# A change to a kernel

A Trainium2 kernel in Tile. Each change is traced through the code before it is run; then its result is given, and at the end why.

## The inputs

From the reference program:

~~~python
D_MODEL = 1024
BATCH = 1
SEQ = 512
DEPTH = 1
N_MEM = 256
GDN_HEADS = 8
GDN_DK = 128
GDN_DV = 128
GDN_KW = GDN_HEADS * GDN_DK
GDN_VW = GDN_HEADS * GDN_DV
SHORT_CONV = 4
CHUNK = 64
CONV_CH = D_MODEL
CONV_WIDTH = 31
XATTN_HEADS = 4
XATTN_HD = D_MODEL // XATTN_HEADS
D_FF = 2816
QKV_W = 2 * GDN_KW + GDN_VW
IN_SIZES = (QKV_W, GDN_VW, GDN_HEADS, GDN_HEADS, 2 * CONV_CH, 2 * D_MODEL)
IN_WIDTH = QKV_W + GDN_VW + 2 * GDN_HEADS + 2 * CONV_CH + 2 * D_MODEL
DN_ALPHA = (2 * DEPTH) ** 0.25
DN_BETA = (8 * DEPTH) ** -0.25
LN_EPS = 1e-5
RMS_EPS = 1e-6
_first_inputs = first_inputs
_narrow_inputs = first_inputs
HEAD_DIM = 64
RET_HEADS = 8
NSA_HEADS = 8
NSA_KV_HEADS = 2
NSA_GROUP = NSA_HEADS // NSA_KV_HEADS
D_RET = RET_HEADS * HEAD_DIM
D_NSA = NSA_HEADS * HEAD_DIM
D_MIX = D_RET + D_NSA
D_KV = NSA_KV_HEADS * HEAD_DIM
N_BRANCH = 3
RET_CHUNK = 128
ROPE_THETA = 10000.0
CMP_BLOCK = 32
CMP_STRIDE = 16
CMP_HIDDEN = 256
SLC_BLOCK = 64
SLC_TOPK = 16
EPS = 1e-6
def setup_inputs(seed=0):
    out = dict(first_inputs(seed))
    for name, value in second_inputs(seed + 1).items():
        if name != "x":
            out[name + "_2"] = value
    for name, value in third_inputs(seed + 2).items():
        if name != "x":
            out[name + "_3"] = value
    return out
def setup_inputs(seed=0):
    import zlib
    import numpy as np
    out = dict(_drawn_inputs(seed))
    spreads = {}
    factors = {'b_gate_3': 8.0}
    for name, (base, spread) in spreads.items():
        noise = np.random.default_rng([zlib.crc32(name.encode()), seed]).standard_normal(out[name].shape)
        drawn = base * np.exp(spread * noise) if base else spread * noise
        out[name] = __import__('jax').numpy.asarray(drawn.astype(out[name].dtype))
    for name, factor in factors.items():
        out[name] = (out[name] * factor).astype(out[name].dtype)
    return out
~~~

## The kernel

This version passes the check below. Parts that the changes do not touch are left out, as marked.

~~~python
import math
from contextlib import ExitStack
import numpy as np
import concourse.bass as bass
import concourse.tile as tile
from concourse import mybir
from concourse._compat import with_exitstack
FT = mybir.dt.float32
FR = mybir.dt.float32r
AF = mybir.ActivationFunctionType
OP = mybir.AluOpType
AX = mybir.AxisListType
PSUM = bass.MemoryType.PSUM
DRAM = bass.MemoryType.DRAM
T = 512
D = 1024
FF = 2816
ALPHA = 2.0 ** 0.25
# ... lines 19 to 24 stand in the diff
    j = np.arange(128)[None, :]
    m = np.zeros((12, 128, 128), f32)
    m[0] = p == j
    m[1] = p <= j
# ... lines 29 to 44 left out
    rope = np.concatenate([c, c, -s, s], 1).reshape(4, 128, 128).transpose(1, 0, 2)
# ... lines 46 to 49 left out
    cr, sr, cc, sc = (np.asarray(v, f32) for v in (np.cos(ar), np.sin(ar), np.cos(ac), np.sin(ac)))
# ... lines 51 to 61 left out
    cneg = np.where(valid > 0, 0.0, NEG).astype(f32)
# ... lines 63 to 72 left out
class Act:
    def __init__(self, make, per=2):
        self.make, self.per, self.tiles = make, per, {}
    def pair(self, i):
        if i not in self.tiles:
            self.tiles[i] = (self.make(), self.make())
        return self.tiles[i]
    def hi(self, k):
        return self.pair(k // self.per)[0][:, k % self.per]
# ... lines 82 to 88 stand in the diff
    def nm(x):
# ... lines 90 to 115 stand in the diff
        PE.matmul(o, lhsT, rhs, start=start, stop=stop)
    def mm3(o, lh, rh, start, stop):
        pe_ns[0] += 650.0
        PE.matmul(o, lh[1], rh[0], start=start, stop=False)
        PE.matmul(o, lh[0], rh[1], start=False, stop=False)
        PE.matmul(o, lh[0], rh[0], start=False, stop=stop)
    def run(*gens):
        for g in gens:
            for _ in g:
                pass
    def seq(*gens):
        for g in gens:
            yield from g
    def interleave(*weighted):
        live = [[g, w, 0.0] for g, w in weighted]
        while live:
            it = min(live, key=lambda e: e[2] / e[1])
            before = pe_ns[0]
            try:
                next(it[0])
            except StopIteration:
                live.remove(it)
# ... lines 138 to 147 stand in the diff
    def columns(rows):
        r = t1()
        V.memset(r, 0.0)
        at = 0
        for key, src in rows:
            n, w = src.shape
# ... lines 154 to 158 left out
        c = cpool.tile([128, 128], FT, name=nm("cols"))
        A.copy(c, p[:, :128])
        for key, src in rows:
# ... lines 162 to 167 left out
        S.dma_start(t, bass.AP(tensor=ap.tensor, offset=ap.offset, ap=[[0, 128], [1, n]]))
        return t
    def wide_row(name):
        t = slot(FT, (128, D))
        ap = a[name]
        S.dma_start(t, bass.AP(tensor=ap.tensor, offset=ap.offset, ap=[[0, 128], [1, D]]))
        return t
# ... lines 175 to 193 stand in the diff
        for kk in range(2):
            p = tbank()
            for j in range(4):
                PE.transpose(p[:, j], x[:, (4 * kk + j) * 128:(4 * kk + j + 1) * 128], ident)
# ... lines 198 to 201 left out
    def inv_sqrt(o, x, scale, eps, n):
        V.tensor_scalar(o, x, scale, eps, OP.mult, OP.add)
        G.tensor_tensor(o, o, nhalf[:, :n], OP.pow)
    def layer_norm_rows(y, g, b):
        st = tiny((128, 2, 6))
        for i in range(2):
            V.bn_stats(st[:, i], y[:, i * 512:(i + 1) * 512])
        mv = tiny((128, 2))
        V.bn_aggr(mv, st)
        r = tiny((128, 1))
# ... lines 212 to 222 stand in the diff
                h, l = wload(src, k0, kn, c0 + f * 128, n * 128)
                for i in range(n):
                    for k in range(kn):
                        cs = slice(i * 128, (i + 1) * 128)
                        mm3(ps[i], (h[:, k, cs], l[:, k, cs]), (act.hi(k0 + k), act.lo(k0 + k)),
                            k0 + k == 0, k0 + k == nk - 1)
                yield
            for i in range(n):
                consume(f + i, ps[i])
            f += n
            yield
    def token_proj(src, c0, cn, act, nk, consume, tail=0):
        ps = [bank() for _ in range(4)]
        per = max(1, min(nk, 1024 // cn))
        chunks = [(k0, min(per, nk - k0)) for k0 in range(0, nk, per)]
        held = []
# ... lines 239 to 244 left out
        for i, (k0, kn) in enumerate(chunks):
# ... lines 246 to 249 left out
            for tt in range(4):
                part(tt, k0, kn, h, l)
            yield
        for tt in range(4):
            for w in held:
# ... lines 255 to 261 stand in the diff
            y = slot(FT, (128, D))
            S.dma_start(y, rows[tt])
            ys.append(y)
        return ys
# ... lines 266 to 272 stand in the diff
        def first(tt, p):
            V.scalar_tensor_tensor(ys[tt][:, :512], ys[tt][:, :512], alpha, p, OP.mult, OP.add)
        def second(tt, p):
            y = ys[tt]
            V.scalar_tensor_tensor(y[:, 512:], y[:, 512:], alpha, p, OP.mult, OP.add)
            if norm is not None:
# ... lines 279 to 289 left out
        yield from token_proj(src, 0, 512, act, nk, first)
        yield from token_proj(src, 512, 512, act, nk, second, tail=3)
    def rms_rows(y):
        junk = slot(FT, (128, D))
        ss = tiny((128, 1))
        A.activation(junk, y, AF.Square, accum_out=ss)
# ... lines 296 to 302 stand in the diff
            ps = []
            for w, c0 in ((wg, gc), (wu, uc)):
                pp = [bank(), bank()]
                ps.append(pp)
                for kh in range(2):
                    hi, lo = wload(w, 4 * kh, 4, c0 + fp * 128, 256)
# ... lines 309 to 314 left out
            for f in range(2):
                sg = t2()
                A.activation(sg, ps[0][f], AF.Silu)
                V.scalar_tensor_tensor(sg, sg, scale, ps[1][f], OP.mult, OP.mult)
                split(sg, h.hi(fp + f), h.lo(fp + f), G)
# ... lines 320 to 326 stand in the diff
        def part(c0):
            def consume(tt, p):
                y = ys[tt][:, c0:c0 + 512]
                V.scalar_tensor_tensor(y, y, ALPHA, p, OP.mult, OP.add)
# ... lines 331 to 341 stand in the diff
            y = slot(FT, (128, D))
            S.dma_start(y, xr[tt * 128:(tt + 1) * 128])
            to_act(y, act, tt)
            x_dram.setdefault("x", []).append(xr[tt * 128:(tt + 1) * 128])
            yield
    KC = {}
    def setup_columns():
# ... lines 349 to 365 left out
        c = cpool.tile([128, 4], FT, name="c4")
        A.copy(c, p[:, :4])
        for i, key in enumerate(("qn2", "ksn", "kwn", "kcn2")):
            cols[key] = c[:, i:i + 1]
        yield
    def tap31(j, c):
# ... lines 372 to 382 stand in the diff
                h, l = wload(w, 0, 8, base + c * 128, 128)
                for k in range(8):
# ... lines 385 to 404 stand in the diff
                p = tbank()
                for j in range(4):
                    c = 4 * kk + j
                    PE.transpose(p[:, j], cv["out"][c // 2][:, c % 2, tt * 128:(tt + 1) * 128], ident)
                A.copy(y[:, kk * 512:(kk + 1) * 512].rearrange("p (j d) -> p j d", j=4), p)
# ... lines 410 to 428 left out
    gd = {}
    def gdn_gates():
        w = dram_w("w_in")
        act = acts["b1_1"]
        dtb, alog = bcast_row("gdn_dt_bias", 8), bcast_row("gdn_a_log", 8)
        h, l = wload(w, 0, 8, 4096, 16)
# ... lines 435 to 441 stand in the diff
            PE.transpose(pt[:, tt, :16], ab[:16, tt * 128:(tt + 1) * 128], ident[:16, :16])
        small = cpool.tile([128, 12, 32], FT, name="gsmall")
        def sm(i):
            return small[:, i].rearrange("p (c h) -> p c h", c=4)
        A.activation(sm(0), pt[:, :, 8:16], AF.Sigmoid)
        V.tensor_tensor(sm(1), pt[:, :, 0:8], dtb[:, None, :].to_broadcast([128, 4, 8]), OP.add)
# ... lines 448 to 472 left out
        A.activation(small[:, 8], small[:, 8], AF.Exp)
        A.activation(small[:, 9], pc[:, 32:64], AF.Exp)
        gd.update(beta=sm(0), gc=sm(5), egc=sm(6), negc=sm(7), kd=sm(8), egl=sm(9))
# ... lines 476 to 493 stand in the diff
            A.activation(x, p, AF.Copy, scale=tap(3))
# ... lines 495 to 556 stand in the diff
            G.tensor_tensor(C, mt, b4(lev[i]), OP.mult)
# ... lines 558 to 575 stand in the diff
                yield
# ... lines 577 to 585 stand in the diff
                A.activation(o[:, c], p[:, 1], AF.Copy, scale=gd["egc"][:, c, h:h + 1])
# ... lines 587 to 598 stand in the diff
            if c < 3:
                Sn = t1()
                if c:
                    V.scalar_tensor_tensor(Sn, Sx, gd["egl"][:, c, h:h + 1], p[:, 1], OP.mult, OP.add)
# ... lines 603 to 610 left out
        s_ = t2((128, 4, 128))
        A.activation(s_, o, AF.Square)
        r = tiny((128, 4))
# ... lines 614 to 619 stand in the diff
            mm3(pz, (hw[:, k], lw[:, k]), (act.hi(k), act.lo(k)), k == 0, k == 7)
# ... lines 621 to 672 stand in the diff
    def mem_kv():
        w = dram_w("w_xkv")
        mem = a["mem"].rearrange("o t d -> (o t) d")
        act = Act(lambda: slot(FR, (128, 4, 256)), 4)
        for tt in range(2):
            y = slot(FT, (128, D))
# ... lines 679 to 697 left out
        for hf in range(2):
            ps = [bank(), bank()]
# ... lines 700 to 711 left out
    def soft(ps, P_, gate=None):
        m = tiny((128, 1))
        V.reduce_max(m, ps, axis=AX.X, negate=True)
        s_ = tiny((128, 1))
        A.activation(P_, ps, AF.Exp, bias=m, scale=1.0, accum_out=s_)
# ... lines 717 to 721 left out
    def cross_attention():
# ... lines 723 to 727 left out
        def consume(f, p):
# ... lines 729 to 731 left out
        def head(h):
            po = [bank(), bank()]
            for tt in range(4):
# ... lines 735 to 738 left out
                P_ = t2()
# ... lines 740 to 756 left out
    n2 = {}
    W2 = {"rq": 0, "rk": 512, "rv": 1024, "rg": 1536, "nq": 2048, "ng": 2560, "ck": 3072, "cv": 3200, "sk": 3328,
          "gl": 3840}
    def head_rms(p, nh):
        s_ = t2((128, 8, 64))
# ... lines 762 to 766 left out
    def nsa_keys():
# ... lines 768 to 771 left out
        def consume(tt, p):
# ... lines 773 to 786 left out
    def nsa_queries():
        w = dram_w("w_in_2")
        act = acts["b1_4"]
        n2["q"] = [slot(FT) for _ in range(2)]
        def consume(tt, p):
            pv = p.rearrange("p (h d) -> p h d", h=8)
            r = head_rms(pv, 8)
            q = t2((128, 8, 64))
            V.tensor_tensor(q, pv, r[:, :, None].to_broadcast([128, 8, 64]), OP.mult)
            V.tensor_scalar(q, q, 0.125, None, OP.mult)
            pt = tbank()
            for j in range(4):
                PE.transpose(pt[:, j], q[:, 2 * j:2 * j + 2].rearrange("p u d -> p (u d)"), ident)
            for j in range(2):
                A.activation(n2["q"][j][:, :, tt * 128:(tt + 1) * 128], pt[:, 2 * j:2 * j + 2], AF.Copy,
                             scale=cols["qn2"])
        yield from token_proj(w, W2["nq"], 512, act, 8, consume)
    def nsa_gates():
        w = dram_w("w_in_2")
        act = acts["b1_4"]
        h, l = wload(w, 0, 8, W2["gl"], 24)
        p = bank()
        for k in range(8):
            mm3(p[:24], (h[:, k], l[:, k]), (act.hi(k), act.lo(k)), k == 0, k == 7)
        s_ = t2()
        A.activation(s_[:24], p[:24], AF.Sigmoid, bias=cols["bg2"][:24])
        pt = tbank()
        for tt in range(4):
            PE.transpose(pt[:, tt, :24], s_[:24, tt * 128:(tt + 1) * 128], ident[:24, :24])
        g = cpool.tile([128, 4, 24], FT, name="nsag")
        A.copy(g, pt[:, :, :24])
        n2["gate"] = g
        yield
    def compress():
# ... lines 821 to 824 left out
        raw = []
        def consume(f, p):
# ... lines 827 to 831 left out
        for i, nmx in enumerate(("k", "v")):
# ... lines 833 to 843 left out
            for g in range(2):
                p = bank()
                mm(p, dup[:, g], raw[i])
                for par in range(2):
                    ps_ = slice(par * 64, (par + 1) * 64)
                    src = p[ps_, par:par + 1]
# ... lines 850 to 875 left out
            if nmx == "k":
                s_ = t2()
# ... lines 878 to 890 left out
            else:
                vc = cpool.tile([64, 64], FT, name="vc")
                A.copy(vc, p[:64, :64])
                n2["vc"] = vc
            yield
        cm = slot(FT, (128, 2, 4, 2, 64))
        S.dma_start(cm, a["k_cmp"])
# ... lines 898 to 904 stand in the diff
            nk = (tt + 1) * 128
            for hp in range(2):
                h = 2 * j + hp
                hs = slice(hp * 64, (hp + 1) * 64)
                p = tbank((128, T))
                mm(p[:, :64], q[hs, ts_], n2["kc"][hs])
                P_ = t1()
# ... lines 912 to 914 left out
                s_ = tiny((128, 1))
# ... lines 916 to 926 left out
                for b in range(2):
# ... lines 928 to 930 left out
                    P_ = t2()
# ... lines 932 to 943 left out
        V.tensor_mul(u, po, n2["ng"][j // 2][:, j % 2])
        split(u, n2["act"].hi(4 + j), n2["act"].lo(4 + j))
        yield
    def ret_qk(key, c0):
        w = dram_w("w_in_2")
        act = acts["b1_4"]
        n2[key] = [slot(FT) for _ in range(2)]
        def consume(tt, p):
            pv = p.rearrange("p (h u d) -> p h u d", h=8, u=2)
            o, s_ = t2((128, 8, 2, 32)), t2((128, 8, 2, 32))
# ... lines 954 to 966 left out
    def ret_v():
        w = dram_w("w_in_2")
        n2["rv"] = [slot(FT) for _ in range(2)]
        def consume(tt, p):
            A.copy(n2["rv"][tt // 2][:, tt % 2], p)
        yield from token_proj(w, W2["rv"], 512, acts["b1_4"], 8, consume)
    def silu_proj(key, c0):
        w = dram_w("w_in_2")
        tiles = []
        n2[key] = tiles
        def consume(f, p):
            if f % 2 == 0:
                tiles.append(slot(FT))
# ... lines 980 to 986 stand in the diff
            hs = slice(hp * 64, (hp + 1) * 64)
            dec = t2()
            S.dma_start(dec, a["k_decay"][h])
            for st in range(4):
                n = T - st * 128
                p = tbank((128, T))
                mm(p[:, :n], k[hs, st * 128:(st + 1) * 128], q[hs, st * 128:])
                at = t2()
# ... lines 995 to 997 left out
        of = t2()
# ... lines 999 to 1004 left out
        on = t2((128, 8, 64))
# ... lines 1006 to 1015 left out
    n3 = {}
    def na_qk(key, c0, scale):
        tiles = []
        n3[key] = tiles
        def consume(f, p):
            if f % 2 == 0:
                tiles.append(slot(FT))
            A.activation(tiles[f // 2][:, f % 2], p, AF.Copy, scale=scale)
        yield from feature_proj(dram_w("w_in_3"), c0, 4, acts["b2"], 8, consume)
    def na_v():
        n3["v"] = [slot(FT) for _ in range(2)]
        def consume(tt, p):
            A.copy(n3["v"][tt // 2][:, tt % 2], p)
        yield from token_proj(dram_w("w_in_3"), 1024, 512, acts["b2"], 8, consume)
    def rpb_tables():
        scr = dpool.tile([120, 64, 128], FT, name="rpbscr")
        z = t1()
        V.memset(z, 0.0)
        S.dma_start(z[:120, 48:79], a["na_rpb_3"].rearrange("o h r c -> (o h r) c"))
        S.dma_start(scr, z[:120, None, :].to_broadcast([120, 64, 128]))
        win = cpool.tile([128, 64], FT, name="win")
# ... lines 1037 to 1043 stand in the diff
            hs = slice(hp * 64, (hp + 1) * 64)
            tab = slot(FT, (128, 14, 64))
            scr = n3["scr"]
            for hf in range(2):
                src = scr[h * 15:h * 15 + 1, 0:1, 0:1]
                S.dma_start(tab[hf * 64:(hf + 1) * 64],
# ... lines 1050 to 1052 left out
            for tt in range(4):
# ... lines 1054 to 1056 left out
                P_ = t2()
# ... lines 1058 to 1060 left out
                s_ = tiny((128, 1))
# ... lines 1062 to 1076 left out
    def mla_latents():
# ... lines 1078 to 1083 left out
        def consume(tt, p):
            ts_ = slice(tt * 128, (tt + 1) * 128)
            s_ = t2()
# ... lines 1087 to 1106 left out
    def rope32(o, x, tt, nh):
# ... lines 1108 to 1110 left out
        s_ = t2((128, 8, 2, 2, 8))
# ... lines 1112 to 1117 left out
    def mla_up():
# ... lines 1119 to 1128 left out
        for tt in range(4):
# ... lines 1130 to 1155 left out
            G.tensor_copy(kr[:, :, 64:], n3["kpe"][:, tt][:, None, :].to_broadcast([128, 8, 32]))
            for i in range(2):
                p = tbank()
                for j in range(4):
                    PE.transpose(p[:96, j], kr[:, 4 * i + j], ident)
                for j in range(2):
# ... lines 1162 to 1168 stand in the diff
            q, k = n3["mq"][j][:96, hp], n3["mk"][j][:96, hp]
            for tt in range(4):
                ts_ = slice(tt * 128, (tt + 1) * 128)
                p = tbank((128, T))
                mm(p, q[:, ts_], k)
                P_ = t2()
                soft(p, P_)
                yield
                p = tbank()
                for kt in range(4):
                    PE.transpose(p[:, kt], P_[:, kt * 128:(kt + 1) * 128], ident)
                pt = t2((128, 4, 128))
                A.copy(pt, p)
                for kt in range(4):
                    mm(po[hs, ts_], n3["mv"][kt // 2][:, kt % 2, h], pt[:, kt], kt == 0, kt == 3)
# ... lines 1184 to 1245 stand in the diff
    "w_mix_out", "ln2_g", "ln2_b", "w_xq", "w_xkv", "w_xo", "ln3_g", "ln3_b", "ffn2_wg", "ffn2_wu", "ffn2_wd", "ln4_g",
    "ln4_b", "norm_w_2", "w_in_2", "ret_norm_w_2", "q_norm_w_2", "k_norm_cmp_2", "k_norm_slc_2", "k_norm_win_2",
    "cmp_pos_k_2", "cmp_w1_k_2", "cmp_w2_k_2", "cmp_pos_v_2", "cmp_w1_v_2", "cmp_w2_v_2", "b_gate_2", "w_out_2",
    "w_in_3", "b_gate_3", "na_rpb_3", "mla_q_norm_3", "mla_w_uq_3", "mla_kv_norm_3", "mla_w_ukv_3", "w_branch_na_3",
    "w_branch_mla_3", "w_out_3", "ln1_g_3", "ln1_b_3", "w_ffn_in_3", "w_ffn_out_3", "ln2_g_3", "ln2_b_3",
# ... lines 1251 to 1266 left out
~~~

## The check

Each version is built for the chip and then run in the instruction-level simulator with its race detector on. The run must end, and the outputs must be finite and agree with the reference within bounds. A version can fail by a data race, a semaphore race, a deadlock, NaN or inf, wrong values, a read of memory that it has not written, or a refusal by the build. The simulator fills memory that was never written with NaN and refuses most reads of bytes that still belong to an earlier tile. Tile gives a tile its slot at its first write; tiles of one tag take their slots in the order in which the code first writes them, while other ready work may be reordered; a deadlock over slots is found when the kernel is built.

## Change 1, to the kernel above

~~~diff
--- before.py
+++ after.py
@@ -19,6 +19,8 @@
 LN_EPS = 1e-5
 RMS_EPS = 1e-6
 NEG = -1e30
+MARKS = None
+CONV_LATER = 0
 def shape_constants():
     f32 = np.float32
     p = np.arange(128)[:, None]
@@ -82,7 +84,7 @@
     def lo(self, k):
         return self.pair(k // self.per)[1][:, k % self.per]
 @with_exitstack
-def kernel_body(ctx: ExitStack, tc: tile.TileContext, a: dict, out: bass.AP, upto=99, manual=False):
+def kernel_body(ctx: ExitStack, tc: tile.TileContext, a: dict, out: bass.AP, upto=99):
     nc = tc.nc
     V, A, G, PE, S = nc.vector, nc.scalar, nc.gpsimd, nc.tensor, nc.sync
     n_names = [0]
@@ -90,26 +92,45 @@
         n_names[0] += 1
         return f"{x}{n_names[0]}"
     cpool = ctx.enter_context(tc.tile_pool(name="cpool", bufs=1))
-    spool = ctx.enter_context(tc.tile_pool(name="spool", bufs=30))
-    wpool = ctx.enter_context(tc.tile_pool(name="wpool", bufs=3))
-    tpool = ctx.enter_context(tc.tile_pool(name="tpool", bufs=10))
+    xpool = ctx.enter_context(tc.tile_pool(name="xpool", bufs=8))
     ypool = ctx.enter_context(tc.tile_pool(name="ypool", bufs=10))
-    psum = ctx.enter_context(tc.tile_pool(name="psum", bufs=5, space=PSUM))
     dpool = ctx.enter_context(tc.tile_pool(name="dpool", bufs=1, space=DRAM))
-    if manual:
-        ctx.enter_context(tc.manual_schedule())
-    def slot(dt=FR, shape=(128, 2, T)):
-        return spool.tile(list(shape), dt, tag="s", name=nm("s"))
+    now = {}
+    class phase:
+        def __init__(self, banks, work, lo=None):
+            self.banks, self.work, self.lo = banks, work, lo or V
+        def __enter__(self):
+            self.stack = ExitStack()
+            self.ps = self.stack.enter_context(tc.tile_pool(name=nm("ps"), bufs=1, space=PSUM, reuse_waits="tile"))
+            self.sb = self.stack.enter_context(tc.tile_pool(name=nm("sb"), bufs=1, reuse_waits="tile"))
+            self.before = dict(now)
+            now["ps"] = self.ps
+            now["lo"] = self.lo
+            now.update({("ps", t): self.ps for t in self.banks})
+            now.update({("psn", t): n for t, n in self.banks.items()})
+            now.update({("sb", t): (self.sb, n) for t, n in self.work.items()})
+            return self
+        def __exit__(self, *e):
+            self.stack.close()
+            now.clear()
+            now.update(self.before)
+    def work(tag, shape, dt=FT):
+        pool, n = now["sb", tag]
+        return pool.tile(list(shape), dt, tag=tag, name=nm(tag), bufs=n)
+    def slot(dt=FR, shape=(128, 2, T), tag="m"):
+        return work(tag, shape, dt)
+    def xslot():
+        return xpool.tile([128, 2, T], FR, tag="x", name=nm("x"))
     def t2(shape=(128, T), dt=FT):
-        return tpool.tile(list(shape), dt, tag="t2", name=nm("t2"))
+        return work("t2", shape, dt)
     def t1(shape=(128, 128), dt=FT):
         return ypool.tile(list(shape), dt, tag="t1", name=nm("t1"))
     def tiny(shape):
-        return ypool.tile(list(shape), FT, tag="tiny", name=nm("tiny"), bufs=16)
-    def bank(shape=(128, T)):
-        return psum.tile(list(shape), FT, tag="mm", name=nm("mm"), bufs=5)
+        return ypool.tile(list(shape), FT, tag="tiny", name=nm("tiny"), bufs=24)
+    def bank(shape=(128, T), tag="pj"):
+        return now["ps", tag].tile(list(shape), FT, tag=tag, name=nm("mm"), bufs=now["psn", tag])
     def tbank(shape=(128, 4, 128)):
-        return psum.tile(list(shape), FT, tag="tp", name=nm("tp"), bufs=3)
+        return bank(shape, "tp")
     pe_ns = [0.0]
     def mm(o, lhsT, rhs, start=True, stop=True):
         pe_ns[0] += 300.0
@@ -138,10 +159,8 @@
                 continue
             it[2] += pe_ns[0] - before + 50.0
             yield
-    sq = cpool.tile([128, 12, 128], FT, name="sq")
-    S.dma_start(sq, a["k_squares"])
-    ident, triu, gneg, cneg, ones = sq[:, 0], sq[:, 1], sq[:, 2], sq[:, 3], sq[:, 11]
-    lev = [sq[:, 4 + i] for i in range(7)]
+    ident = cpool.tile([128, 128], FT, name="ident")
+    S.dma_start(ident, a["k_squares"][:, 0])
     nhalf = cpool.tile([128, 8], FT, name="nhalf")
     V.memset(nhalf, -0.5)
     cols = {}
@@ -175,19 +194,16 @@
     def dram_w(name):
         ap = a[name]
         return ap.rearrange("o r c -> (o r) c") if len(ap.shape) == 3 else ap
-    def wload(src, k0, kn, c0, cn):
-        n = kn * cn
-        raw = wpool.tile([128, 1024], FT, tag="wr", name=nm("wr"), bufs=4)
-        hi = wpool.tile([128, 1024], FR, tag="wh", name=nm("wh"), bufs=4)
-        lo = wpool.tile([128, 1024], FR, tag="wl", name=nm("wl"), bufs=4)
-        rv, hv, lv = (t[:, :n].rearrange("p (k c) -> p k c", k=kn) for t in (raw, hi, lo))
-        S.dma_start(rv, src[k0 * 128:(k0 + kn) * 128, c0:c0 + cn].rearrange("(k p) c -> p k c", p=128))
-        A.copy(hi[:, :n], raw[:, :n])
-        V.tensor_sub(lo[:, :n], raw[:, :n], hi[:, :n].bitcast(FT))
-        return hv, lv
     def split(src, hi, lo, eng=None):
         A.copy(hi, src)
         (eng or V).tensor_sub(lo, src, hi.bitcast(FT))
+    def wload(src, k0, kn, c0, cn):
+        n = kn * cn
+        raw, hi, lo = work("wr", (128, 1024)), work("wh", (128, 1024), FR), work("wl", (128, 1024), FR)
+        rv, hv, lv = (t[:, :n].rearrange("p (k c) -> p k c", k=kn) for t in (raw, hi, lo))
+        S.dma_start(rv, src[k0 * 128:(k0 + kn) * 128, c0:c0 + cn].rearrange("(k p) c -> p k c", p=128))
+        split(raw[:, :n], hi[:, :n], lo[:, :n], now["lo"])
+        return hv, lv
     def new_act():
         return Act(slot)
     def to_act(x, act, tt):
@@ -212,11 +228,11 @@
         inv_sqrt(r, mv[:, 1:2], 1.0, LN_EPS, 1)
         V.scalar_tensor_tensor(y, y, mv[:, 0:1], g, OP.subtract, OP.mult)
         V.scalar_tensor_tensor(y, y, r, b, OP.mult, OP.add)
-    def feature_proj(src, c0, nf, act, nk, consume):
+    def feature_proj(src, c0, nf, act, nk, consume, tag="pj"):
         f = 0
         while f < nf:
             n = min(2, nf - f)
-            ps = [bank() for _ in range(n)]
+            ps = [bank(tag=tag) for _ in range(n)]
             step = 8 // n if nk > 8 // n else nk
             for k0 in range(0, nk, step):
                 kn = min(step, nk - k0)
@@ -255,7 +271,7 @@
                 part(tt, *w)
             consume(tt, ps[tt])
             yield
-    x_dram = {}
+    x_dram, acts = {}, {}
     def residual(rows):
         ys = []
         for tt in range(4):
@@ -266,7 +282,7 @@
     def block_out(act, nk, src, ys, alpha, norm, key, dest=None):
         if norm is not None:
             g, b = wide_row(norm[0]), wide_row(norm[1])
-        new = new_act()
+        new = Act(xslot)
         acts[key] = new
         if key == "b1_4":
             nw = wide_row("norm_w_2")
@@ -296,7 +312,6 @@
         r = tiny((128, 1))
         inv_sqrt(r, ss, 1.0 / D, RMS_EPS, 1)
         return r
-    acts = {}
     def swiglu(act, wg, gc, wu, uc, scale, h, f0, f1):
         wg, wu = dram_w(wg), dram_w(wu)
         for fp in range(f0, f1, 2):
@@ -320,7 +335,7 @@
             yield
     def ffn(act, wg, gc, wu, uc, wd, scale, res, norm, key, dest=None):
         cut = 12
-        h = new_act()
+        h = Act(lambda: slot(tag="h"))
         yield from swiglu(act, wg, gc, wu, uc, scale, h, 0, cut)
         ys = residual(res)
         src = dram_w(wd)
@@ -331,11 +346,11 @@
             return consume
         for c0 in (0, 512):
             yield from token_proj(src, c0, 512, h, cut, part(c0))
-        h2 = new_act()
+        h2 = Act(lambda: slot(tag="h"))
         yield from swiglu(act, wg, gc + cut * 128, wu, uc + cut * 128, scale, h2, 0, 22 - cut)
         yield from block_out(h2, 22 - cut, src[cut * 128:], ys, 1.0, norm, key, dest)
     def load_x():
-        act = new_act()
+        act = Act(xslot)
         acts["x"] = act
         xr = a["x"].rearrange("o t d -> (o t) d")
         for tt in range(4):
@@ -372,11 +387,12 @@
         i = j * 8 + c
         return cols[f"taps{i // 124}"][:, i % 124:i % 124 + 1]
     cv = {}
-    def glu_conv():
+    def glu_conv(c0, c1):
         w = dram_w("w_in")
         act = acts["b1_1"]
-        cv["out"] = [slot(FT) for _ in range(4)]
-        for c in range(8):
+        for c in range(c0, c1):
+            if c % 2 == 0:
+                cv.setdefault("out", []).append(slot(FT, tag="ma"))
             ps = []
             for base in (4112, 4112 + 1024):
                 p = bank()
@@ -385,20 +401,21 @@
                     mm3(p, (h[:, k], l[:, k]), (act.hi(k), act.lo(k)), k == 0, k == 7)
                 ps.append(p)
                 yield
-            pad = slot(FT, (128, T + 30))
+            pad = work("pad", (128, T + 30))
             V.memset(pad[:, :30], 0.0)
-            sg = t2()
+            sg = work("sg", (128, T))
             A.activation(sg, ps[1], AF.Sigmoid)
             V.tensor_mul(pad[:, 30:], sg, ps[0])
             o = cv["out"][c // 2][:, c % 2]
-            V.tensor_scalar(o, pad[:, 0:T], tap31(0, c), cols["convb"][:, c:c + 1], OP.mult, OP.add)
-            for j in range(1, 31):
-                V.scalar_tensor_tensor(o, pad[:, j:j + T], tap31(j, c), o, OP.mult, OP.add)
+            with tc.high_priority(-CONV_LATER):
+                V.tensor_scalar(o, pad[:, 0:T], tap31(0, c), cols["convb"][:, c:c + 1], OP.mult, OP.add)
+                for j in range(1, 31):
+                    V.scalar_tensor_tensor(o, pad[:, j:j + T], tap31(j, c), o, OP.mult, OP.add)
             yield
     def conv_norm():
         ys = []
         for tt in range(4):
-            y = slot(FT, (128, D))
+            y = slot(FT, (128, D), "ma")
             st = tiny((128, 2, 6))
             ps = []
             for kk in range(2):
@@ -435,7 +452,7 @@
         p = bank()
         for k in range(8):
             mm3(p[:16], (h[:, k], l[:, k]), (act.hi(k), act.lo(k)), k == 0, k == 7)
-        ab = t2()
+        ab = work("sg", (128, T))
         A.copy(ab[:16], p[:16])
         pt = tbank()
         for tt in range(4):
@@ -476,18 +493,18 @@
         yield
     def four(x, h):
         return x[:, :, h:h + 1].to_broadcast([128, 4, 128])
-    def gdn_head(h):
+    def gdn_rows(h):
         w = dram_w("w_in")
         act = acts["b1_1"]
-        qkv = []
-        for i in range(3):
+        kq = slot(FT, (128, 4, 2, 128), "kq")
+        vk = slot(FT, (128, 2, 4, 128), "vk")
+        v, kdec = vk[:, 0], vk[:, 1]
+        for i in (1, 0, 2):
             hw, lw = wload(w, 0, 8, i * 1024 + h * 128, 128)
             p = bank()
             for k in range(8):
                 mm3(p, (hw[:, k], lw[:, k]), (act.hi(k), act.lo(k)), k == 0, k == 7)
-                if k == 3:
-                    yield
-            x = t2()
+            x = work("xr", (128, T))
             def tap(j):
                 c = j * 24 + i * 8 + h
                 return cols["q4"][:, c:c + 1]
@@ -495,62 +512,56 @@
             for d in range(1, 4):
                 V.scalar_tensor_tensor(x[:, d:], p[:, :T - d], tap(3 - d), x[:, d:], OP.mult, OP.add)
             A.activation(x, x, AF.Silu)
-            qkv.append(x)
-            yield
-        rows = []
-        for i in range(3):
+            yield
             p = tbank()
             for c in range(4):
-                PE.transpose(p[:, c], qkv[i][:, c * 128:(c + 1) * 128], ident)
+                PE.transpose(p[:, c], x[:, c * 128:(c + 1) * 128], ident)
             if i == 2:
-                vk = slot(FT, (128, 2, 4, 128))
-                v, kdec = vk[:, 0], vk[:, 1]
                 A.copy(v, p)
-                rows.append(v)
                 break
-            s_ = t2((128, 4, 128))
+            s_ = work("sq", (128, 4, 128))
             A.activation(s_, p, AF.Square)
             r = tiny((128, 4))
             V.reduce_sum(r, s_, axis=AX.X)
+            inv_sqrt(r, r, 1.0, RMS_EPS, 4)
             if i == 0:
-                inv_sqrt(r, r, 1.0, RMS_EPS, 4)
                 V.tensor_scalar(r, r, 128 ** -0.5, None, OP.mult)
-            else:
-                inv_sqrt(r, r, 1.0, RMS_EPS, 4)
             V.tensor_tensor(s_, p, r[:, :, None].to_broadcast([128, 4, 128]), OP.mult)
-            rows.append(s_)
-            yield
-        qn, kn, v = rows
-        kq = slot(FT, (128, 4, 2, 128))
-        for i, src in ((0, kn), (1, qn)):
+            yield
             p = tbank()
             for c in range(4):
-                PE.transpose(p[:, c], src[:, c], ident)
-            A.copy(kq[:, :, i], p)
-        G.tensor_tensor(kdec, kn, four(gd["kd"], h), OP.mult)
+                PE.transpose(p[:, c], s_[:, c], ident)
+            A.copy(kq[:, :, 1 - i], p)
+            if i == 1:
+                G.tensor_tensor(kdec, s_, four(gd["kd"], h), OP.mult)
+            yield
+        gd["rows", h] = kq, v, kdec
         yield
-        p = tbank()
+    def gdn_head(h):
+        while ("rows", h) not in gd:
+            yield
+        kq, v, kdec = gd["rows", h]
+        p = bank(tag="gt", shape=(128, 4, 128))
         dt_ = t2((128, 4, 128))
         for c in range(4):
             PE.transpose(p[:, c], gd["gc"][:, c, h:h + 1].to_broadcast([128, 128]), ident)
         for c in range(4):
             V.scalar_tensor_tensor(dt_[:, c], p[:, c], gd["gc"][:, c, h:h + 1], gneg, OP.subtract, OP.add)
         A.activation(dt_, dt_, AF.Exp)
-        ma = slot(FT, (128, 2, 4, 128))
-        mt, at = ma[:, 0], ma[:, 1]
+        mc, yx = slot(FT, (128, 2, 4, 128), "mc"), slot(FT, (128, 2, 4, 128), "yx")
+        at = work("at", (128, 4, 128))
+        mt, C, Y, X = mc[:, 0], mc[:, 1], yx[:, 0], yx[:, 1]
         for cc in range(2):
-            p = tbank((128, 2, 2, 128))
+            p = bank(tag="gt", shape=(128, 2, 2, 128))
             for c in range(2):
                 ch = 2 * cc + c
                 mm(p[:, c], kq[:, ch, 0], kq[:, ch])
-            V.tensor_tensor(at[:, 2 * cc:2 * cc + 2], p[:, :, 1], dt_[:, 2 * cc:2 * cc + 2], OP.mult)
             for c in range(2):
                 ch = 2 * cc + c
                 V.scalar_tensor_tensor(mt[:, ch], p[:, c, 0], gd["beta"][:, ch, h:h + 1], dt_[:, ch],
                                        OP.mult, OP.mult)
+            V.tensor_tensor(at[:, 2 * cc:2 * cc + 2], p[:, :, 1], dt_[:, 2 * cc:2 * cc + 2], OP.mult)
         yield
-        yx, pc_ = slot(FT, (128, 2, 4, 128)), slot(FT, (128, 2, 4, 128))
-        Y, X, P_, C = yx[:, 0], yx[:, 1], pc_[:, 0], pc_[:, 1]
         def b4(m):
             return m[:, None, :].to_broadcast([128, 4, 128])
         for i in range(7):
@@ -558,18 +569,18 @@
             if i == 0:
                 V.tensor_tensor(Y, b4(ident), C, OP.subtract)
             else:
-                p = tbank()
+                p = bank(tag="gt", shape=(128, 4, 128))
                 for c in range(4):
                     mm(p[:, c], C[:, c], X[:, c])
-                A.copy(P_, p)
-                yield
-                p = tbank()
+                A.copy(X, p)
+                yield
+                p = bank(tag="gt", shape=(128, 4, 128))
                 for c in range(4):
-                    mm(p[:, c], P_[:, c], Y[:, c])
+                    mm(p[:, c], X[:, c], Y[:, c])
                 V.tensor_tensor(Y, Y, p, OP.subtract)
             yield
             if i < 6:
-                p = tbank()
+                p = bank(tag="gt", shape=(128, 4, 128))
                 for c in range(4):
                     PE.transpose(p[:, c], Y[:, c], ident)
                 A.copy(X, p)
@@ -577,9 +588,9 @@
         o = t2((128, 4, 128))
         Sx = None
         for c in range(4):
-            p = tbank()
             r = t1()
             if c:
+                p = bank(tag="gt", shape=(128, 4, 128))
                 mm(p[:, 0], kq[:, c, 0], Sx)
                 mm(p[:, 1], kq[:, c, 1], Sx)
                 V.scalar_tensor_tensor(r, p[:, 0], gd["negc"][:, c, h:h + 1], v[:, c], OP.mult, OP.add)
@@ -587,12 +598,12 @@
             else:
                 r = v[:, 0]
             yield
-            p = tbank()
+            p = bank(tag="gt", shape=(128, 4, 128))
             mm(p[:, 0], Y[:, c], r)
             vn = t1()
             V.tensor_scalar(vn, p[:, 0], gd["beta"][:, c, h:h + 1], None, OP.mult)
             yield
-            p = tbank()
+            p = bank(tag="gt", shape=(128, 4, 128))
             if c < 3:
                 mm(p[:, 1], kdec[:, c], vn)
             mm(p[:, 0], at[:, c], vn)
@@ -614,6 +625,8 @@
         V.reduce_sum(r, s_, axis=AX.X)
         inv_sqrt(r, r, 1.0 / 128, RMS_EPS, 4)
         G.tensor_tensor(o, o, r[:, :, None].to_broadcast([128, 4, 128]), OP.mult)
+        w = dram_w("w_in")
+        act = acts["b1_1"]
         hw, lw = wload(w, 0, 8, 3072 + h * 128, 128)
         pz = bank()
         for k in range(8):
@@ -621,52 +634,50 @@
         z = t2()
         A.activation(z, pz, AF.Silu)
         yield
-        p = tbank()
+        p = bank(tag="gt", shape=(128, 4, 128))
         for c in range(4):
             PE.transpose(p[:, c], o[:, c], ident)
-        if h % 2 == 0:
-            gd[f"o{h // 2}"] = slot(FT)
-        V.scalar_tensor_tensor(gd[f"o{h // 2}"][:, h % 2], p.rearrange("p a b -> p (a b)"), cols["gng"], z,
+        if h // 2 not in gd:
+            gd[h // 2] = slot(FT, tag="ma")
+        V.scalar_tensor_tensor(gd[h // 2][:, h % 2], p.rearrange("p a b -> p (a b)"), cols["gng"], z,
                                OP.mult, OP.mult)
         yield
-    def gate_proj(key, wname, c0, act, bias):
+    def gate_proj(key, wname, c0, act, bias, tag="m", bt="pj"):
         w = dram_w(wname)
         tiles = []
         gd[key] = tiles
         def consume(f, p):
             if f % 2 == 0:
-                tiles.append(slot(FT))
+                tiles.append(slot(FT, tag=tag))
             b = 0.0 if bias is None else bias[:, f:f + 1]
             A.activation(tiles[f // 2][:, f % 2], p, AF.Sigmoid, bias=b)
-        yield from feature_proj(w, c0, 8, act, 8, consume)
+        yield from feature_proj(w, c0, 8, act, 8, consume, bt)
     def split_o():
         act = new_act()
         gd["oact"] = act
         for f in range(8):
-            split(gd[f"o{f // 2}"][:, f % 2], act.hi(f), act.lo(f))
+            split(gd[f // 2][:, f % 2], act.hi(f), act.lo(f))
             if f % 2:
                 yield
-    def merge(ykey, ka, kb, wa, acta, wb, actb, nk, bias):
-        wa, wb = dram_w(wa), dram_w(wb)
-        act = new_act()
+    def gated(key, w, act, nk, bias):
+        w = dram_w(w)
+        for f in range(8):
+            p = bank()
+            h, l = wload(w, 0, nk, f * 128, 128)
+            for k in range(nk):
+                mm3(p, (h[:, k], l[:, k]), (act.hi(k), act.lo(k)), k == 0, k == nk - 1)
+            u = gd[key][f // 2][:, f % 2]
+            if bias is None:
+                V.tensor_mul(u, u, p)
+            else:
+                V.scalar_tensor_tensor(u, p, bias[:, f:f + 1], u, OP.add, OP.mult)
+            yield f
+    def merge(ykey, ka, kb, wb, actb, nk, bias, tag):
+        act = Act(lambda: slot(tag=tag))
         acts[ykey] = act
-        for f in range(8):
-            ps = []
-            for w, src in ((wa, acta), (wb, actb)):
-                p = bank()
-                h, l = wload(w, 0, nk, f * 128, 128)
-                for k in range(nk):
-                    mm3(p, (h[:, k], l[:, k]), (src.hi(k), src.lo(k)), k == 0, k == nk - 1)
-                ps.append(p)
-                yield
+        for f in gated(kb, wb, actb, nk, bias):
             u = t2()
-            V.tensor_mul(u, gd[ka][f // 2][:, f % 2], ps[0])
-            t = t2()
-            if bias is None:
-                V.tensor_mul(t, gd[kb][f // 2][:, f % 2], ps[1])
-            else:
-                V.scalar_tensor_tensor(t, ps[1], bias[:, f:f + 1], gd[kb][f // 2][:, f % 2], OP.add, OP.mult)
-            G.tensor_tensor(u, u, t, OP.add)
+            G.tensor_tensor(u, gd[ka][f // 2][:, f % 2], gd[kb][f // 2][:, f % 2], OP.add)
             split(u, act.hi(f), act.lo(f))
             yield
     xa = {}
@@ -898,7 +909,7 @@
         n2["cm"] = cm
     def nsa_pair(j):
         g = j // 2
-        po = bank()
+        po = bank(tag="po")
         q = n2["q"][j // 2][:, j % 2]
         for tt in range(4):
             ts_ = slice(tt * 128, (tt + 1) * 128)
@@ -980,7 +991,7 @@
             A.activation(tiles[f // 2][:, f % 2], p, AF.Silu)
         yield from feature_proj(w, c0, 4, acts["b1_4"], 8, consume)
     def ret_pair(j):
-        po = bank()
+        po = bank(tag="po")
         q, k = n2["rq"][j // 2][:, j % 2], n2["rk"][j // 2][:, j % 2]
         for hp in range(2):
             h = 2 * j + hp
@@ -1037,7 +1048,7 @@
         S.dma_start(win, a["k_win"])
         n3["scr"], n3["win"] = scr, win
     def na_pair(j):
-        po = bank()
+        po = bank(tag="po")
         q, k = n3["q"][j // 2][:, j % 2], n3["k"][j // 2][:, j % 2]
         for hp in range(2):
             h = 2 * j + hp
@@ -1162,7 +1173,7 @@
                     A.copy(n3["mk"][2 * i + j][:96, :, ts_], p[:96, 2 * j:2 * j + 2])
             yield
     def mla_pair(j):
-        po = bank()
+        po = bank(tag="po")
         for hp in range(2):
             h = 2 * j + hp
             hs = slice(hp * 64, (hp + 1) * 64)
@@ -1184,62 +1195,121 @@
                 yield
         split(po, n3["ml"].hi(j), n3["ml"].lo(j))
         yield
-    run(setup_columns())
-    run(load_x())
-    run(ffn(acts["x"], "ffn1_wg", 0, "ffn1_wu", 0, "ffn1_wd", 0.5, x_dram["x"], ("ln1_g", "ln1_b"), "b1_1",
-            out if upto == 1 else None))
+    def mark(label):
+        if MARKS is not None:
+            MARKS.append((label, n_names[0]))
+    def mark(label):
+        if MARKS is not None:
+            MARKS.append((label, n_names[0]))
+    def w_tags(n):
+        return {"wr": n, "wh": n, "wl": n}
+    FFN_PHASE = ({"pj": 5, "tp": 3}, {"h": 12, "m": 8, "t2": 4, **w_tags(5)})
+    mark("ffn1")
+    with phase(*FFN_PHASE):
+        run(load_x())
+        first = ffn(acts["x"], "ffn1_wg", 0, "ffn1_wu", 0, "ffn1_wd", 0.5, x_dram["x"], ("ln1_g", "ln1_b"), "b1_1",
+                    out if upto == 1 else None)
+        for _ in range(4):
+            next(first)
+        run(setup_columns())
+        sq = cpool.tile([128, 11, 128], FT, name="sq")
+        S.dma_start(sq, a["k_squares"][:, 1:])
+        triu, gneg, cneg, ones = sq[:, 0], sq[:, 1], sq[:, 2], sq[:, 10]
+        lev = [sq[:, 3 + i] for i in range(7)]
+        run(first)
     if upto == 1:
         return
-    run(gdn_gates())
-    heads = [seq(gdn_head(0), gdn_head(2), gdn_head(4), gdn_head(6)),
-             seq(gdn_head(1), gdn_head(3), gdn_head(5), gdn_head(7))]
-    run(interleave((glu_conv(), 1.0), (interleave((heads[0], 1.0), (heads[1], 1.0)), 1.0)))
-    run(interleave((gate_proj("ga", "w_in", 6160, acts["b1_1"], None), 1.0), (conv_norm(), 0.3)))
-    run(gate_proj("gcx", "w_in", 7184, acts["b1_1"], None))
-    run(split_o())
-    run(merge("y1", "ga", "gcx", "w_gdn_out", gd["oact"], "w_conv_out", cv["act"], 8, cols["bco"]))
-    run(block_out(acts["y1"], 8, dram_w("w_mix_out"), residual(x_dram["b1_1"]), ALPHA, ("ln2_g", "ln2_b"), "b1_2",
-                  dest=out if upto == 2 else None))
+    with ExitStack() as outer:
+        outer.enter_context(phase({}, {"ma": 12}))
+        mark("gdn")
+        with phase({"pj": 3, "tp": 2, "gt": 3},
+                   {"kq": 3, "vk": 3, "mc": 2, "yx": 2, "at": 2, "pad": 2, "sg": 1, "xr": 3, "sq": 2, "t2": 5,
+                    **w_tags(3)}, G):
+            run(gdn_gates())
+            run(gdn_rows(0), glu_conv(0, 1), gdn_rows(1), glu_conv(1, 2))
+            proj = seq(*[g for h in range(2, 8) for g in (gdn_rows(h), glu_conv(h, h + 1))],
+                       gate_proj("ga", "w_in", 6160, acts["b1_1"], None, "ma"))
+            chains = interleave((seq(*[gdn_head(h) for h in (0, 2, 4, 6)]), 1.0),
+                                (seq(*[gdn_head(h) for h in (1, 3, 5, 7)]), 1.0))
+            run(interleave((proj, 1.2), (chains, 1.0)))
+        mark("mix2")
+        with phase({"pj": 5, "tp": 3}, {"m": 12, "t2": 5, **w_tags(4)}):
+            run(gate_proj("gcx", "w_in", 7184, acts["b1_1"], None))
+            run(split_o())
+            run(gated("ga", "w_gdn_out", gd["oact"], 8, None))
+            run(conv_norm())
+            run(merge("y1", "ga", "gcx", "w_conv_out", cv["act"], 8, cols["bco"], "ma"))
+            mark("mixout")
+            run(block_out(acts["y1"], 8, dram_w("w_mix_out"), residual(x_dram["b1_1"]), ALPHA, ("ln2_g", "ln2_b"), "b1_2",
+                          out if upto == 2 else None))
     if upto == 2:
         return
-    run(mem_kv())
-    run(cross_attention())
-    run(block_out(acts["xo"], 8, dram_w("w_xo"), residual(x_dram["b1_2"]), ALPHA, ("ln3_g", "ln3_b"), "b1_3",
-                  dest=out if upto == 3 else None))
+    mark("xa")
+    with phase({"pj": 5, "tp": 3}, {"m": 20, "t2": 8, **w_tags(4)}):
+        run(mem_kv())
+        run(cross_attention())
+        mark("xo")
+        run(block_out(acts["xo"], 8, dram_w("w_xo"), residual(x_dram["b1_2"]), ALPHA, ("ln3_g", "ln3_b"), "b1_3",
+                      out if upto == 3 else None))
     if upto == 3:
         return
-    run(ffn(acts["b1_3"], "ffn2_wg", 0, "ffn2_wu", 0, "ffn2_wd", 0.5, x_dram["b1_3"], ("ln4_g", "ln4_b"), "b1_4",
-            out if upto == 4 else None))
+    mark("ffn2")
+    with phase(*FFN_PHASE):
+        run(ffn(acts["b1_3"], "ffn2_wg", 0, "ffn2_wu", 0, "ffn2_wd", 0.5, x_dram["b1_3"], ("ln4_g", "ln4_b"), "b1_4",
+                out if upto == 4 else None))
     if upto == 4:
         return
-    rt = slot(FT, (128, 4, 128))
-    S.dma_start(rt, a["k_rope"])
-    n2["rope"] = rt
-    run(nsa_keys(), nsa_queries(), nsa_gates(), compress())
-    run(silu_proj("ng", W2["ng"]))
-    n2["act"] = new_act()
-    run(interleave((seq(*[nsa_pair(j) for j in range(4)]), 1.0),
-                   (seq(ret_qk("rq", W2["rq"]), ret_qk("rk", W2["rk"]), ret_v(), silu_proj("rg", W2["rg"])), 1.0)))
-    run(*[ret_pair(j) for j in range(4)])
-    run(block_out(n2["act"], 8, dram_w("w_out_2"), residual(x_dram["b1_4"]), 1.0, None, "b2", dest=out if upto == 5 else None))
+    mark("nsa1")
+    with ExitStack() as outer:
+        outer.enter_context(phase({}, {"m": 26, **w_tags(3)}))
+        with phase({"pj": 5, "tp": 3}, {"t2": 8}):
+            rt = slot(FT, (128, 4, 128))
+            S.dma_start(rt, a["k_rope"])
+            n2["rope"] = rt
+            run(ret_qk("rq", W2["rq"]), ret_qk("rk", W2["rk"]), ret_v())
+            run(nsa_keys(), nsa_queries(), nsa_gates(), compress())
+        mark("nsa2")
+        n2["act"] = new_act()
+        with phase({"pj": 2, "po": 2, "tp": 4}, {"t2": 8}):
+            run(silu_proj("ng", W2["ng"]))
+            run(silu_proj("rg", W2["rg"]))
+            run(interleave((seq(*[nsa_pair(j) for j in range(4)]), 1.0),
+                           (seq(*[ret_pair(j) for j in range(4)]), 0.4)))
+        mark("out2")
+        with phase({"pj": 5, "tp": 3}, {"t2": 8}):
+            run(block_out(n2["act"], 8, dram_w("w_out_2"), residual(x_dram["b1_4"]), 1.0, None, "b2",
+                          out if upto == 5 else None))
     if upto == 5:
         return
-    rpb_tables()
-    run(na_qk("q", 0, 0.125), na_qk("k", 512, 1.0), na_v())
-    n3["na"] = new_act()
-    run(interleave((seq(*[na_pair(j) for j in range(4)]), 1.0),
-                   (seq(mla_latents(), gate_proj("g3a", "w_in_3", 1952, acts["b2"], cols["bg3"][:, 0:8])), 1.0)))
-    run(mla_up())
-    n3["ml"] = new_act()
-    run(interleave((seq(*[mla_pair(j) for j in range(4)]), 1.0),
-                   (gate_proj("g3b", "w_in_3", 2976, acts["b2"], cols["bg3"][:, 8:16]), 1.0)))
-    run(merge("y3", "g3a", "g3b", "w_branch_na_3", n3["na"], "w_branch_mla_3", n3["ml"], 4, None))
-    run(block_out(acts["y3"], 8, dram_w("w_out_3"), residual(x_dram["b2"]), ALPHA, ("ln1_g_3", "ln1_b_3"), "b3_1",
-                  dest=out if upto == 6 else None))
+    mark("na1")
+    with ExitStack() as outer:
+        outer.enter_context(phase({}, {"m": 26, "t2": 8, **w_tags(3)}))
+        with phase({"pj": 5, "tp": 3}, {}):
+            rpb_tables()
+            run(na_qk("q", 0, 0.125), na_qk("k", 512, 1.0), na_v(), mla_latents())
+        mark("na2")
+        n3["na"] = new_act()
+        with phase({"pj": 2, "po": 1, "tp": 5}, {}):
+            run(interleave((seq(*[na_pair(j) for j in range(4)]), 1.0),
+                           (gate_proj("g3a", "w_in_3", 1952, acts["b2"], cols["bg3"][:, 0:8]), 1.0)))
+            mark("mla1")
+            run(mla_up())
+            mark("mla2")
+            n3["ml"] = new_act()
+            run(interleave((seq(*[mla_pair(j) for j in range(4)]), 1.0),
+                           (gate_proj("g3b", "w_in_3", 2976, acts["b2"], cols["bg3"][:, 8:16]), 1.0)))
+        mark("out3")
+        with phase({"pj": 5, "tp": 3}, {}):
+            run(gated("g3a", "w_branch_na_3", n3["na"], 4, None))
+            run(merge("y3", "g3a", "g3b", "w_branch_mla_3", n3["ml"], 4, None, "m"))
+            run(block_out(acts["y3"], 8, dram_w("w_out_3"), residual(x_dram["b2"]), ALPHA, ("ln1_g_3", "ln1_b_3"), "b3_1",
+                          out if upto == 6 else None))
     if upto == 6:
         return
-    run(ffn(acts["b3_1"], "w_ffn_in_3", 0, "w_ffn_in_3", FF, "w_ffn_out_3", 1.0, x_dram["b3_1"],
-            ("ln2_g_3", "ln2_b_3"), "b3_2", out))
+    mark("ffn3")
+    with phase(*FFN_PHASE):
+        run(ffn(acts["b3_1"], "w_ffn_in_3", 0, "w_ffn_in_3", FF, "w_ffn_out_3", 1.0, x_dram["b3_1"],
+                ("ln2_g_3", "ln2_b_3"), "b3_2", out))
 _INS = [
     "x", "mem", "ffn1_wg", "ffn1_wu", "ffn1_wd", "ln1_g", "ln1_b", "w_in", "gdn_conv_qkv", "gdn_a_log", "gdn_dt_bias",
     "gdn_norm_g", "w_gdn_out", "conv_dw_w", "conv_dw_b", "conv_ln_g", "conv_ln_b", "w_conv_out", "b_conv_out",
~~~

### Trace

1. Hunks in order.
- `MARKS`, `CONV_LATER = 0`; `manual` dropped.
- Pools: `xpool` 8, `ypool`; class `phase` opens a PSUM and an SBUF pool per phase; tags through `work`, `bank(tag)`; `tiny` 24.
- `ident` loaded alone; `sq` moves down.
- `wload` uses `work`, low half on `now["lo"]`.
- `feature_proj` tag; `acts` moved; `block_out`, `load_x` use `xslot`; `ffn` uses tag "h".
- `glu_conv(c0, c1)`: "ma", "pad", "sg". `conv_norm` rows in "ma". `ab` in "sg".
- `gdn_head` split into `gdn_rows` ("kq", "vk", "xr", "sq") and `gdn_head` ("mc", "yx", "at", bank "gt"); `P_` replaced by `X`; output `gd[h // 2]` in "ma".
- `gate_proj` tags; `merge` split into `gated` and `merge`; pair functions use bank "po".
- Driver: phases with new counts and order.

2. PSUM. FFN 5+3, gdn 3+2+3, nsa2 2+2+4, na2 2+1+5: 8 banks each. The outer phases have `{}` banks, and each inner pool closes before the next opens. `token_proj` needs 4 "pj"; the printed calls in `ret_v`, `nsa_queries`, `na_v` and `block_out` sit in 5-bank phases. `silu_proj` and `gate_proj` hold n = 2 against "pj" 2, both consumed before the next pair. The `mla_up` projection lines, under "pj" 2, are left out.

3. SBUF, KiB per partition. Always open: `xpool` 8×4 = 32, "t1" 10×0.5 = 5, "tiny" and `cpool` roughly 12. FFN: 48+32+8+60 = 148. gdn: "ma" 48; kq 12, vk 12, mc 8, yx 8, at 4, pad 2×2168 B, xr 6, sq 4, sg 2, t2 10, weights 36, together about 154. mix2: 48+48+10+48 = 154. xa: 80+16+48 = 144. nsa and na: 104+36+16 = 156. The largest total is about 205 by estimate. The Trainium skill (SBUF — State Buffer) gives about 208 usable. The byte sum cannot be formed, since some `cpool` tiles are left out. For scale, the passing version held 120+48+20 = 188 in its main pools; the new peak is 156+32 = 188 with `sq` no larger. Only "tiny" grows, by 8 small slots.

4. Tag lookup. `now` keeps only open phases. gdn has no "m": does any function there call plain `slot`? `gdn_rows`, `gdn_head`, `glu_conv` and `gate_proj(..., "ma")` all name tags. `gdn_gates` calls `bcast_row`, whose allocation line is left out. `rt = slot(...)` finds "m" in the outer nsa phase. `n2["act"] = new_act()` allocates lazily, also from the outer "m". `rpb_tables` uses `t1` and `cpool`.

5. Constants. `sq` holds planes 1..11, so triu, gneg, cneg = 0, 1, 2; `ones` = 10 (old 11); `lev` = 3..9 (old 4..10). All shift by one. The four `next(first)` run only weight matmuls, Silu and `split`; `setup_columns` and the `sq` DMA follow and precede `block_out`. Lines of `setup_columns` that might name `ones` before its assignment are left out.

6. "x" slots. An activation has 8 chunks, `per=2`, so 4 pairs = 8 slots, all of `xpool`. Does the new activation wait on a reader that waits on it? In `ffn` the last readers of the old one are the second `swiglu` matmuls, traced before `block_out`. In mix2 `b1_1` is last read by `gate_proj("gcx")`. With `key == "b1_4"` only one `Act(xslot)` is printed. Old readers depend on nothing new, so slots free in time.

7. "h" and "m" in FFN. `cut = 12` gives 6 pairs = 12 slots. `h2` takes 10, first written after both `token_proj` calls read `h`. "m": 4 residual rows plus g, b, and nw for b1_4 = 7, plus a `junk`, = 8; each `junk` is written once and freed. `token_proj` with `tail=3` holds 3 weight chunks; nsa and na phases have exactly 3 "wh"/"wl" slots. Earlier chunks are fully read before, so three held fit; lines 239 to 249 are left out.

8. "ma", 12 slots. Conv outputs 4, gdn outputs 4, "ga" 4 = 12 by the end of gdn. In mix2 `split_o` frees the 4 gdn outputs; `conv_norm` then writes 4 rows `y`. Conv outputs free after the tt = 3 transposes, rows free after `cv["act"]` is made. `merge` needs 8 beside 4 "ga": 12. "m" in mix2: gcx 4 + oact 8 = 12; `gated("ga")` frees oact before `cv["act"]` takes 8. The norm rows of `conv_norm` are left out. At `block_out`, residual 4 + g, b 2 follow the end of `merge`.

9. `gdn_rows`. Order i = 1, 0, 2. i = 1 (k): `kq[:, :, 0]`, then `kdec`; i = 0 (q): `kq[:, :, 1]`, scaled by 128^-0.5; matches the old `((0, kn), (1, qn))`. i = 2 writes `v` and breaks, then `gd["rows", h]` is set. "sq" 2 and "xr" 3 are used one at a time. The `while` in `gdn_head` yields; each spin adds 50, so `proj` advances.

10. Slot cycle on "kq"/"vk" (3). Rows 3 needs a `kq` and a `vk` slot released, likely head 0's; rows h likely head h-3's. Head 0's ending calls `wload` and `bank()` on tags shared with `proj`. Can rows h be traced ahead and hold those tags? Costs: rows 3×8×650 + 2×8×650 for glu ≈ 26 000 per head, /1.2 ≈ 21 700. A head chain: 2+48+about 18 `mm` at 300 ≈ 20 400, plus 5 200 = 25 600. Rows 3 starts at proj time 21 700, when heads 0 and 1 are each under half done (both end near 51 000). So rows 3 and glu 3 are traced before head 0's ending.

11. Following that. Rows 3, i = 1: `A.copy(kq[:, :, 0], p)` waits for head 0's `kq`, holding a "tp" bank. `kq` of head 0 is last read at c = 3 by `mm(p[:, 1], kq[:, c, 1], Sx)`; `vk` by the `v[:, 3]` read. Both come before head 0's `wload`. Up to there head 0 needs "gt", "t1", its own "t2", `mc`, `yx`, `at`: no tag that `gdn_rows` or `glu_conv` writes ("tiny" comes after). So head 0 releases both without `proj`, and rows 3 continues.

12. Later trips. Heads 0, 1 end near 51 000, after rows 4 (starts 43 400), which needs head 1's `kq`: same argument. Rows 5 at 65 000 needs head 2, whose `mc`, `yx`, `at` were freed by head 0's c loop. Heads 2, 3 end near 102 000, after rows 6 (86 700) is traced. Rows 6 needs head 3; head 3's `dt_` follows the "t2" tiles of heads 0, 1 (5 slots), whose endings follow only rows ≤ 4 in weight order. Rows 7 (108 000) needs head 4, whose `dt_` follows `z` of heads 2, 3, whose `wload` follows rows 6. No cycle. "gt": each chain holds one bank over a yield, 2 of 3.

13. `X` for `P_`. `A.copy(X, p)` overwrites X after the four matmuls that read it; the next matmul reads X and Y; X is rebuilt from Y for i < 6. `C` is rewritten per level from `mt`, the other half of `mc`. At c = 0 no bank is taken for the `kq` products and `r = v[:, 0]`; line 586 stands in the `if c` branch. `gd[h // 2]` integer keys clash with nothing.

14. `gated`/`merge`. ga·(W·o), then gcx·(p + bias), then the sum: the old formula. GpSimd reads only SBUF there; in `split(..., G)` of `wload` raw and hi are SBUF, as the Trainium skill (PSUM — Partial Sum Buffer) requires.

15. nsa2 and na2. "po" 2 serves one `nsa_pair` and one `ret_pair`; "po" 1 serves sequential pairs. "m" in nsa: rope 1, ret 6, q 2, cm 1, ng 2, rg 2, act 8 = 22, plus keys left out, against 26.

16. Weighing. No printed line gives a certain fault. The risks are a slot cycle in counts resting on unseen lines ("m" 26, mix2 12, weights 3) and space. The riskiest new access is `A.copy(kq[:, :, 1 - i], p)` of rows 3, closed by head 0's last read `mm(p[:, 1], kq[:, c, 1], Sx)` preceding its `wload`. A pass is forecast, with a build-time deadlock the main alternative.

Verdict before the run: it passes the check (chance of passing: 52 in 100).

### Result

The version passed the check.

## Why change 1 passed

A near version deadlocked:

~~~text
DeadlockException: Deadlock detected!
Tile m2036_11938 (needed by I-11940, InstActivation from kernel.py::311) is waiting for a slot of tag 'm' of pool 'sb1722' (bufs=7); all of that tag's slots are held by m1843_10597, m1844_10599, m1845_10601, m1846_10603, m1991_11661, m1992_11663, m1993_11665.
If the tiles on a line above must be live at the same time, raise bufs= for their tag or give some of them another tag.
  line 1333, in kernel: with tile.TileContext(nc) as tc:
~~~

From that version to this one:

~~~diff
--- before.py
+++ after.py
@@ -1204,5 +1204,5 @@
     def w_tags(n):
         return {"wr": n, "wh": n, "wl": n}
-    FFN_PHASE = ({"pj": 5, "tp": 3}, {"h": 12, "m": 7, "t2": 4, **w_tags(5)})
+    FFN_PHASE = ({"pj": 5, "tp": 3}, {"h": 12, "m": 8, "t2": 4, **w_tags(5)})
     mark("ffn1")
     with phase(*FFN_PHASE):
~~~

The tightest proven place is tag "m" in `FFN_PHASE`. The rule comes from the code and the message: a tile gets its slot at its first write, so a tag's `bufs` must cover all its tiles that are live together.

In the second `ffn`, with key "b1_4", `residual` takes four rows through `slot(FT, (128, D))`, and `block_out` takes `g`, `b` and `nw = wide_row("norm_w_2")`: 4 + 3 = 7. `rms_rows` then asks for `junk = slot(FT, (128, D))`, the eighth. `"m": 8` supplies it, and `junk` is free again after its single write.

With `"m": 7` the build stopped: `m2036_11938`, needed by `I-11940`, an InstActivation, waited in pool `sb1722`. The message places it at `kernel.py::311`, the line before `r = tiny((128, 1))` that opens the hunk at line 312: `A.activation(junk, y, AF.Square, accum_out=ss)`. The seven holders form two runs, `m1843_10597` to `m1846_10603` and `m1991_11661` to `m1993_11665`, likely the four rows and `g`, `b`, `nw`. The activation itself reads one row, and the other six likely have readers behind it; the call of `rms_rows` and the reader of `nw` are left out.

Before the change these tiles shared tag "s" with 30 slots. The deadlocked version gave no program. The passing version ran in the simulator; on a chip it is not run.

The trace in hindsight. The forecast was right. Step 7 decided it with 7 + `junk` = 8, though step 16 ranked `kq` riskier.

Step 10, "2+48+about 18 `mm`": the `cc` and `c` loops give 4, and the chunk loop 6+4+3+4 = 17. That is 69 × 300 = 20 700, so 25 900 per head, not 25 600. By matmul cost alone, heads end near 51 800 and 103 600, not 51 000 and 102 000 (step 12). Step 5, "only weight matmuls, Silu and `split`": weight DMAs run too, and the four `next(first)` stop before the Silu. Step 12, "each chain holds one bank over a yield": no printed `yield` stands between the writes of a "gt" bank and its reads.

Step 3 guessed `cpool`; steps 2, 4, 5, 7, 8 and 15 rested on left-out lines. The pass settles space, tag lookup and slot cycles for this build.

To carry over. When one shared pool tag is split into per-phase tags with small `bufs`, count the tiles live together at each phase's peak. Include tiles taken only on one branch, such as `key == "b1_4"`, and throwaway outputs such as `junk`.
